# Two-layer decoder step with paged key caches, top-k attention and feed-forward

A Trainium2 kernel in Tile, and a series of changes to it. Each change is traced through the code, then its result is given.

The kernel carries 256 prompt tokens and 64 sample tokens, held transposed, through two layers of attention and feed-forward work. `Stream` loads weight chunks into `raw`, splits them into high and low parts in `hl`, and TensorE accumulates three products per block in `acc`; a job's `epi` function then takes the sums out of PSUM. Other work, such as the index scores, the top-k selection and the bias tables, is written as generators that `Lanes` resumes at fixed rates each time `run` calls `steps()`. Large activations share the four slots of the `big` pool, and scratch tiles rotate by tag. The order of accesses to one tile follows from the order in which the code emits them, and a tile's slot comes free when all of its accesses are done.

## The inputs

The reference program's inputs, by name, type and shape:

~~~text
x_prompt: float32 [1, 256, 2048]
x_sample: float32 [8, 8, 2048]
cache_k_a: float32 [1, 160, 128, 4, 128]
cache_v_a: float32 [1, 160, 128, 4, 128]
cache_kidx_a: float32 [1, 160, 128, 64]
cache_k_b: float32 [8, 2048, 4, 128]
cache_v_b: float32 [8, 2048, 4, 128]
state_ffn: float32 [2, 8, 2, 5504]
page_table: int32 [8, 16]
a_w_in: float32 [1, 2048, 4176]
a_w_o: float32 [1, 2048, 2048]
a_kn_g: float32 [1, 64]
a_kn_b: float32 [1, 64]
b_w_kv: float32 [2048, 1024]
b_w_q: float32 [1, 2048, 6144]
b_w_o: float32 [1, 2048, 2048]
ffn_w_up: float32 [2, 2048, 11008]
ffn_conv_w: float32 [2, 3, 5504]
ffn_conv_b: float32 [2, 5504]
ffn_w_down: float32 [2, 5504, 2048]
ln_g: float32 [2, 2, 2048]
ln_b: float32 [2, 2, 2048]
rel_bias: float32 [32, 16]
~~~

## The kernel

This version passes the check below. Parts that the changes do not touch are left out, as marked.

~~~python
from contextlib import ExitStack
import concourse.bass as bass
import concourse.tile as tile
from concourse import mybir
from concourse._compat import with_exitstack
F = mybir.dt.float32
FR = mybir.dt.float32r
BF = mybir.dt.bfloat16
F16 = mybir.dt.float16
I32 = mybir.dt.int32
AF = mybir.ActivationFunctionType
OP = mybir.AluOpType
AX = mybir.AxisListType
NPR = 256
NSM = 64
NT = NPR + NSM
NX = NT + 2
DM = 2048
KD = DM // 128
NH = 16
NKV = 4
HD = 128
DFF = 5504
NF = DFF // 128
PAST = 2048
NEWC = 64
LOGW = PAST + NEWC
TOPK_P = 64
TOPK_S = 256
SCALE = HD ** -0.5
ALPHA = 4.0 ** 0.25
EPS = 1e-5
BIG = 1e38
NEGM = 1e30
TR0 = 2055
TRW = 2312
BW = 1856
TG = ((2, 64), (0, 128), (1, 128))
FGROUPS = [3] + [4] * 10
A_K, A_V, A_QI, A_KI = 2048, 2560, 3072, 4096
class Stream:
# ... lines 42 to 51 left out
    def add(self, job):
        job.first = len(self.chunks)
        for k0 in range(0, job.nk, job.kc):
            for i in range(len(job.cols)):
                self.chunks.append((job, i, k0, min(job.kc, job.nk - k0)))
        job.last = len(self.chunks)
        return job
    def load(self, n):
        job, i, k0, nk = self.chunks[n]
        c0, w = job.cols[i]
        raw = self.raw_p.tile([128, 1024], F, name="raw", tag="raw")
        self.nc.sync.dma_start(
            out=raw[:, :nk * w].rearrange("p (k c) -> p k c", c=w),
            in_=job.w[:, job.k0 + k0:job.k0 + k0 + nk, c0:c0 + w],
        )
        self.raws[n] = raw
    def split(self, n):
# ... lines 69 to 71 left out
        hl = self.hl_p.tile([128, 2, 1024], FR, name="hl", tag="hl")
# ... lines 73 to 79 left out
        self.hls[n] = hl
    def ahead(self):
        n = self.done
        end = len(self.chunks) if self.limit is None else self.limit
        while self.cut < min(n + self.nhl, end):
            if self.loaded == self.cut:
                self.load(self.loaded)
                self.loaded += 1
            self.split(self.cut)
            self.cut += 1
        while self.loaded < min(n + self.nhl + self.nraw, end):
            self.load(self.loaded)
            self.loaded += 1
    def run(self, job, steps, upto=None):
        nc = self.nc
        accs = job.accs
        while self.done < (job.last if upto is None else job.first + upto):
            n = self.done
            self.ahead()
            _, i, k0, nk = self.chunks[n]
            w = job.cols[i][1]
            tiles = [(c, min(128, w - c)) for c in range(0, w, 128)]
            if k0 == 0:
                accs[i] = [self.acc_p.tile([128, 512], F, name="acc", tag="acc") for _ in tiles]
            hl = self.hls.pop(n)
            for (c, cw), acc in zip(tiles, accs[i]):
                for k in range(nk):
                    xh, xl = job.mv(k0 + k)
                    o = k * w + c
                    st, sp = k0 + k == 0, k0 + k == job.nk - 1
                    hi, lo = hl[:, 0, o:o + cw], hl[:, 1, o:o + cw]
                    nx = job.nx
                    nc.tensor.matmul(acc[:cw, :nx], hi, xh, start=st, stop=False)
                    nc.tensor.matmul(acc[:cw, :nx], hi, xl, start=False, stop=False)
                    nc.tensor.matmul(acc[:cw, :nx], lo, xh, start=False, stop=sp)
                    if self.fine and k == 1:
                        steps()
                if c == 0 and len(tiles) > 1:
                    steps()
            self.done += 1
            if k0 + nk == job.nk:
                job.epi(i, accs.pop(i))
            steps()
class Job:
    def __init__(self, w, cols, nk, mv, epi, k0=0, kc=4, on_pool=0, nx=NT):
        self.on_pool, self.accs, self.nx = on_pool, {}, nx
        self.w, self.cols, self.nk, self.mv, self.epi, self.k0, self.kc = w, cols, nk, mv, epi, k0, kc
class Lanes:
    def __init__(self):
        self.lanes = []
    def add(self, gen, rate):
        lane = [gen, rate, 0.0]
        self.lanes.append(lane)
        return lane
    def __call__(self):
        for lane in list(self.lanes):
            lane[2] += lane[1]
            while lane[2] >= 1.0:
                lane[2] -= 1.0
                if next(lane[0], "end") == "end":
                    self.lanes.remove(lane)
                    break
    def drain(self, which=None):
        while any(which is None or x is which for x in self.lanes):
            self()
O1 = (0, 0, 1, 0, 0, 1, 0, 0, 1, 0, 0, 1)
O2 = (0, 1, 0, 0, 1, 0, 0, 1, 0, 0, 0, 0)
LAG = 1
def chain(*gens):
    for g in gens:
        yield from g
# ... lines 151 to 160 left out
):
    nc = tc.nc
    ve, se, te, ge, sy = nc.vector, nc.scalar, nc.tensor, nc.gpsimd, nc.sync
    PS = bass.MemoryType.PSUM
    const = ctx.enter_context(tc.tile_pool(name="const", bufs=1))
    big_p = ctx.enter_context(tc.tile_pool(name="big", bufs=4))
    raw_p = ctx.enter_context(tc.tile_pool(name="raw", bufs=3))
    hl_p = ctx.enter_context(tc.tile_pool(name="hl", bufs=3))
    acc_p = ctx.enter_context(tc.tile_pool(name="acc", bufs=4, space=PS))
    ps_p = ctx.enter_context(tc.tile_pool(name="ps", bufs=3, space=PS))
    o_p = ctx.enter_context(tc.tile_pool(name="o", bufs=1, space=PS))
    dram = ctx.enter_context(tc.tile_pool(name="dram", bufs=1, space=bass.MemoryType.DRAM))
    def big(name, dt=F):
        return big_p.tile([128, KD * NX], dt, name=name, tag="big")
    def ps(name="ps"):
        return ps_p.tile([128, 512], F, name=name, tag="ps")
    def cols3(t, n=NT):
        return t[:, :KD * n].rearrange("p (k n) -> p k n", n=n)
    turn = [0]
    def evac(out, in_):
        turn[0] ^= 1
        if turn[0]:
            se.activation(out=out, in_=in_, func=AF.Copy)
        else:
            ve.tensor_copy(out, in_)
    idf = const.tile([128, 128], F, name="idf")
    idr = const.tile([128, 128], FR, name="idr")
    ones_s = const.tile([128, 128], F, name="ones_s")
    ones_d = const.tile([128, 128], F, name="ones_d")
    sel = const.tile([128, 16, 16, 8], BF, name="sel")
    lnp = const.tile([128, KD, 4], F, name="lnp")
    lnq = const.tile([128, KD, 4], F, name="lnq")
    zero = const.tile([128, 128], F, name="zero")
    epst = const.tile([128, 1], F, name="epst")
    sy.dma_start(out=idf, in_=c_ident)
    ve.tensor_copy(idr, idf)
    ve.memset(ones_s, 1.0 / 128)
    ve.memset(ones_d, 1.0 / DM)
    ve.memset(zero, 0.0)
    ve.memset(epst, EPS)
    ve.tensor_copy(sel, idf.rearrange("p (j q) -> p j q", q=8).unsqueeze(2).to_broadcast([128, 16, 16, 8]))
    S = {"sel2": sel.rearrange("p j h q -> p j (h q)")}
    S["mr"] = sel.rearrange("p j h q -> p (j h q)").bitcast(F)[:, 0:2 * NT].rearrange("p (k n) -> p k n", k=2)
    st = Stream(tc, raw_p, hl_p, acc_p, 3, 3)
    lanes = Lanes()
    def wview(w):
        return w.rearrange("(k p) n -> p k n", p=128)
    def mv_x(k):
        return S["xh"][:, k, :], S["xl"][:, k, :]
    def mv_r(k):
        lo_upto(k + 1)
        return S["rh"][:, k, :], S["rl"][:, k, :]
    def mv_o(k):
        return S["oh"][:, k, 0:NT], S["ol"][:, k, 0:NT]
    xs = [dram.tile([128, 5120], F, name=f"xs{i}") for i in range(2)]
    gsc = [dram.tile([7, 126, 128], F, name=f"gsc{i}") for i in range(2)]
    tb = dram.tile([16, 384], F, name="tb")
    bsa = dram.tile([16, 8, LOGW], F, name="bsa")
    bsb = dram.tile([16, 8, BW], F, name="bsb")
    trd = dram.tile([16, TRW], F, name="trd")
    W_in, W_oa, W_kv, W_q, W_ob = (wview(w) for w in (a_w_in[0], a_w_o[0], b_w_kv, b_w_q[0], b_w_o[0]))
    jobs = {}
    def job(key, *a, **k):
        jobs[key] = st.add(Job(*a, **k))
    for j in range(4):
        job(("qi", j), W_in, [(A_QI + 256 * j, 256)], KD, mv_x, lambda i, t, j=j: epi_qi(j, t))
        if j == 0:
            job("ki", W_in, [(A_KI, 80)], KD, mv_x, lambda i, t: epi_ki(t), kc=8)
    for nm, c0 in (("k", A_K), ("v", A_V)):
        for j in range(2):
            job((nm, j), W_in, [(c0 + 256 * j, 256)], KD, mv_x, lambda i, t, j=j, nm=nm: epi_kv(nm, j, t))
    for j in range(8):
        job(("q", j), W_in, [(256 * j, 256)], KD, mv_x, lambda i, t, j=j: epi_q(j, t), on_pool=1)
    def ffn_jobs(l):
        Wu, Wd = wview(ffn_w_up[l]), wview(ffn_w_down[l])
        def up(f0, n, wide, raw):
            mv, nx = (mv_r, NX) if raw else (mv_x, NT)
            cols = []
            for a in range(0, n, 2):
                w = 128 * min(2, n - a)
                cols += [(128 * (f0 + a), w), (DFF + 128 * (f0 + a), w)]
            if wide:
                job(("up", l, f0, "w"), Wu, cols[:2], KD, mv, lambda i, t, f0=f0: epi_up(l, f0, i, t, raw), nx=nx)
            for a in range(2 if wide else 0, len(cols), 2):
                for i in range(2):
                    job(("up", l, f0, a + i), Wu, [cols[a + i]], KD, mv,
                        lambda _, t, f=f0 + a, i=i: epi_up(l, f, i, t, raw), nx=nx)
        def down(g, f0, n):
            g0 = g - 1 if n > 4 else g
            for p in range(8):
                job(("down", l, g, p), Wd, [(256 * p, 256)], n, lambda k, g=g0: mv_h(g + k // 4, k % 4),
                    lambda i, t, g=g, p=p: epi_down(l, g, p, t), k0=f0)
        f0 = 0
        starts = []
# ... lines 255 to 268 left out
    def wo_jobs(l, W):
        if l:
            job(("wo", l, 0), W, [(0, 256), (256, 256)], KD, mv_o, lambda i, t: epi_wo(l, i, t))
        for p in range(2 * l, 8):
            job(("wo", l, p), W, [(256 * p, 256)], KD, mv_o, lambda i, t, p=p: epi_wo(l, p, t))
    wo_jobs(0, W_oa)
    starts = ffn_jobs(0)
    job("kvb", W_kv, [(0, 256), (256, 256)], KD, mv_r, lambda i, t: epi_kv("kb", i, t), nx=NX)
    for j in range(2):
        job(("vb", j), W_kv, [(512 + 256 * j, 256)], KD, mv_r, lambda i, t, j=j: epi_kv("vb", j, t), nx=NX)
    for hp in range(8):
        for g in range(3):
# ... lines 281 to 283 left out
    ffn_jobs(1)
    def run(key, upto=None):
        st.run(jobs[key], lanes, upto)
    def ln_prepare():
        R, L = S["R"], S["lnpool"]
# ... lines 289 to 291 left out
        sh = L.tile([128, NT], F, name="sh", tag="sh")
# ... lines 293 to 298 left out
    def scale_hi(d):
        se.activation(out=S["rh"][:, d, 0:NT], in_=S["R"][:, d, :], func=AF.Identity,
                      scale=lnp[:, d, S["which"]:S["which"] + 1])
    def scale_lo(d):
        ve.scalar_tensor_tensor(S["rl"][:, d, 0:NT], S["R"][:, d, :], lnp[:, d, S["which"]:S["which"] + 1],
                                S["rh"][:, d, 0:NT].bitcast(F), OP.mult, OP.subtract)
    def scale_gb(d, n):
        gb = lnp.rearrange("p k (b w) -> p k b w", w=2)[:, d:d + n, :, S["which"]]
        hi, lo = S["rh"][:, d:d + n, NT:NX], S["rl"][:, d:d + n, NT:NX]
        ve.tensor_copy(hi, gb)
        ve.tensor_sub(lo, gb, hi.bitcast(F))
# ... lines 310 to 316 left out
    def gen_lo():
        while S["nlo"] < KD:
            lo_upto(S["nlo"] + 1)
            yield
# ... lines 321 to 365 left out
    def ln_scale(d):
        r, w = S["R"][:, d, :], S["which"]
        se.activation(out=r, in_=r, func=AF.Identity, scale=ALPHA, bias=lnq[:, d, 2 + w:3 + w])
# ... lines 369 to 376 left out
    def fix(acc, t):
        if S["stats"] in lanes.lanes:
            lanes.drain(S["stats"])
        uv = const.tile([128, 2], F, name="uv", tag="uv", bufs=4)
# ... lines 381 to 384 left out
    def ln_begin_sums():
        S["s1"] = S["lnpool"].tile([128, NT], F, name="s1", tag="s1")
        S["s2"] = S["lnpool"].tile([128, NT], F, name="s2", tag="s2")
    def ln_tile(d, pool):
        R, L = S["R"], S["lnpool"]
# ... lines 390 to 393 left out
        if pool:
            sq = S["fp"].tile([128, NT], F, name="sq", tag="sq", bufs=3)
# ... lines 396 to 400 left out
    def ln_end():
        R, L = S["R"], S["fp"]
        tk = S["tk"] = L.tile([128, 16], F, name="tk", tag="tk")
        sq = [L.tile([128, NT], F, name="sq", tag="sq", bufs=3) for _ in range(2)]
# ... lines 405 to 408 left out
        pm, S["pv"] = o_p.tile([128, 512], F, name="pm", tag="o"), ps("pv")
# ... lines 410 to 430 left out
    def out_part(c, t, pool):
        n = (128, 128, 64)[t]
        p = pool.tile([128, 512], F, name="yt", tag="acc" if pool is acc_p else "ps")
# ... lines 434 to 480 left out
    def ln_pair(p, pool, out=False):
        if p == 7 and out:
            ln_end()
        else:
            ln_tile(2 * p, pool)
            ln_tile(2 * p + 1, pool)
    def gen_lo_wo():
        for d in range(0, KD, 4):
            yield
            lo_upto(d // 2 + 2)
            yield
# ... lines 492 to 500 left out
    def ffn_begin(l):
        Fp = S["fp"]
        stn = Fp.tile([20, DFF], F, name="stn", tag="wide")
# ... lines 504 to 506 left out
        lnn = Fp.tile([16, TRW], F, name="lnn", tag="trb")[0:4, 0:DM]
        ge.dma_start(out=lnn[0:2], in_=ln_g[l])
        ge.dma_start(out=lnn[2:4], in_=ln_b[l])
        S["stc"] = Fp.tile([128, NF, 20], F, name="stc", tag="stc")
        S["gl"] = Fp.tile([128, 7, 18, 7], F, name="gl", tag="gl")
        ve.memset(S["gl"][:, 6], 0.0)
        S["E"] = [Fp.tile([128, 338], F, name=f"E{i}", tag=f"E{i}") for i in range(4)]
# ... lines 514 to 516 left out
    def ffn_consts(stn, lnn):
# ... lines 518 to 521 left out
        bm = S["fp"].tile([128, 4], F, name="bmean", tag="bmean")
# ... lines 523 to 538 left out
    def epi_up(l, f0, kind, accs, raw):
        Fp = S["fp"]
        for i, acc in enumerate(accs):
# ... lines 542 to 544 left out
            if raw:
                x = Fp.tile([128, NT], F, name="fx", tag="fx", bufs=4)
                v = fix(acc, x)
            xp, xs_ = x[:, 0:256], x[:, 256:320].rearrange("p (b t) -> p b t", t=8)
            if kind == 0:
# ... lines 550 to 558 left out
                c = Fp.tile([128, 336], F, name="c", tag="c", bufs=4)
# ... lines 560 to 564 left out
            else:
                c = S.pop(("c", f))
                h = Fp.tile([128, NT], F, name="h", tag="h", bufs=3)
# ... lines 568 to 578 left out
    def c_sample(c):
        v = c[:, 258:336]
        return bass.AP(v.tensor, v.offset, [list(v.ap[0]), [10, 8], [1, 8]])
    def group_of(f):
        for g, (f0, n) in enumerate(starts):
            if f0 <= f < f0 + n:
                return g, f - f0
    def mv_h(g, k):
        return S["H"][:, g % 2, k, 0, :], S["H"][:, g % 2, k, 1, :]
# ... lines 588 to 604 left out
    def gen_tables_b():
        Fp = S["fp"]
        tr = Fp.tile([16, TRW], F, name="trb", tag="trb")
        ge.tensor_copy(tr[:, 0:8], S["xl"][0:16, KD - 1, 0:8].bitcast(F))
        ge.dma_start(out=tr, in_=trd)
        for q in range(8):
            sb = Fp.tile([16, BW], F, name="sb", tag="sb")
            mk = Fp.tile([16, 1664], F, name="mk", tag="mk")
# ... lines 613 to 624 left out
    def ffn_tails(l):
        gn = S["fp"].tile([126, 7, 128], F, name="gln", tag="wide")
# ... lines 627 to 640 left out
    def ffn(l, mode):
# ... lines 642 to 645 left out
        for key in [k for k in jobs if isinstance(k, tuple) and k[0] in ("up", "down") and k[1] == l]:
# ... lines 647 to 659 left out
            run(key)
        lanes.drain()
        if mode == "out":
            out_end(S["parts"])
# ... lines 664 to 666 left out
        return True
    def epi_ki(accs):
        kit = S["kit"]
        se.activation(out=kit[:80, :], in_=accs[0][:80, :NT], func=AF.Copy)
    def gen_ki():
        I = S["ip"]
        kit = S["kit"]
        p = ps("wh")
        te.matmul(p[:, :64], S["expand"], kit[:, 256:320], start=True, stop=True)
        wsel = S["wsel"]
        ve.memset(wsel, 0.0)
        pv = p[:, :64].rearrange("p (g b q) -> p g b q", g=2, b=4)
        wv = wsel.rearrange("p (g b) m -> p g b m", g=2)
        for b4 in range(4):
            ve.tensor_mul(wv[:, :, b4, 8 * b4:8 * b4 + 8], pv[:, :, b4, :],
                          S["qsel"].unsqueeze(1).to_broadcast([128, 2, 8]))
        p = ps("kin")
        for t in range(3):
            n = min(128, NT - 128 * t)
            te.transpose(p[:n, 80 * t:80 * t + 80], kit[:80, 128 * t:128 * t + n], idf[:80, :80])
        kin = I.tile([128, 3, 80], F, name="kin", tag="kin")
        ve.memset(kin[64:128, 2, :], 0.0)
        ve.tensor_copy(kin[:, 0:2, :], p[:, :160].rearrange("p (t c) -> p t c", c=80))
        ve.tensor_copy(kin[:64, 2, :], p[:64, 160:240])
        yield
        ve.tensor_scalar(S["wi"], kin[:, 0:2, 64:80], 0.25, None, OP.mult)
        ko = I.tile([128, 3, 64], F, name="ko", tag="ko")
        sq = I.tile([128, 3, 64], F, name="ksq", tag="ksq")
        mu = I.tile([128, 3], F, name="mu", tag="mu")
        ve.tensor_reduce(mu, kin[:, :, 0:64], AX.X, OP.add)
        ve.tensor_scalar(mu, mu, 1.0 / 64, None, OP.mult)
        ve.tensor_sub(ko, kin[:, :, 0:64], mu.unsqueeze(2).to_broadcast([128, 3, 64]))
        ve.tensor_mul(sq, ko, ko)
        va = I.tile([128, 3], F, name="va", tag="va")
        ve.tensor_reduce(va, sq, AX.X, OP.add)
        se.activation(out=va, in_=va, func=AF.Sqrt, scale=1.0 / 64, bias=epst)
        ve.reciprocal(va, va)
        ve.tensor_mul(ko, ko, va.unsqueeze(2).to_broadcast([128, 3, 64]))
        ve.tensor_mul(ko, ko, S["kng"][:, 0, :].unsqueeze(1).to_broadcast([128, 3, 64]))
        ve.tensor_add(ko, ko, S["kng"][:, 1, :].unsqueeze(1).to_broadcast([128, 3, 64]))
        sy.dma_start(out=nki_a_p[0, 0].rearrange("(t p) c -> p t c", p=128), in_=ko[:, 0:2, :])
        sy.dma_start(out=nki_a_s[0].rearrange("b q c -> (b q) c"), in_=ko[:64, 2, :])
        khl = I.tile([128, 3, 2, 64], FR, name="khl", tag="khl3")
        ve.tensor_copy(khl[:, :, 0, :], ko)
        ve.tensor_sub(khl[:, :, 1, :], ko, khl[:, :, 0, :].bitcast(F))
        for _ in range(5):
            yield
        p = ps("kit")
        for t in range(3):
            n = min(128, NT - 128 * t)
            te.transpose(p[:, 128 * t:128 * t + n].bitcast(FR), khl[:n, t].rearrange("p s c -> p (s c)"), idr[:n, :n])
        se.activation(out=S["kitr"], in_=p[:, :NT], func=AF.Copy)
        yield
    def epi_qi(j, accs):
        for i, acc in enumerate(accs):
            for s in range(2):
                h = 2 * (2 * j + i) + s
                src = acc[64 * s:64 * s + 64]
                parts = [(S["qh"][0], S["ql"][0], src[:, 0:256], lambda t: t[:, h, :]),
                         (S["qh"][1], S["ql"][1], src[:, 256:320].rearrange("p (b q) -> p b q", q=8),
                          lambda t: t[:, :, h, :])]
                for th, tl, x, at in parts:
                    for d in (s, 1 - s):
                        se.activation(out=at(th[64 * d:64 * d + 64]), in_=x, func=AF.Copy)
                    for d in (s, 1 - s):
                        ve.tensor_sub(at(tl[64 * d:64 * d + 64]), x, at(th[64 * s:64 * s + 64]).bitcast(F))
    def gen_idx_prompt(h):
        p = ps("is")
        for t in range(2):
            o = p[:, 256 * t:256 * t + 256]
            te.matmul(o, S["qh"][0][:, h, 128 * t:128 * t + 128], S["kitr"][:, 0:256], start=True, stop=False)
            te.matmul(o, S["ql"][0][:, h, 128 * t:128 * t + 128], S["kitr"][:, 0:256], start=False, stop=True)
        tmp = S["ip"].tile([128, 512], F, name="rl", tag="rl", bufs=4)
        se.activation(out=tmp, in_=p, func=AF.Relu, scale=0.125)
        for t in range(2):
            a, x, w = S["scp"][:, t, :], tmp[:, 256 * t:256 * t + 256], S["wi"][:, t, h:h + 1]
            if h == 0:
                ve.tensor_scalar(a, x, w, None, OP.mult)
            else:
                ve.scalar_tensor_tensor(a, x, w, a, OP.mult, OP.add)
        yield
    def kidx_load(b, u):
        t = S["ip"].tile([128, 512], F, name="kx", tag="kx", bufs=4)
# ... lines 750 to 754 left out
    def gen_idx_sample():
        I = S["ip"]
# ... lines 757 to 761 left out
        for n in range(len(order) + 3):
            while nload < min(n // 2 + 4, len(loads)):
                kidx_load(*loads[nload])
                nload += 1
            if n < len(order):
                b, u, v = order[n]
                kx = S["kx", b, u][:, 256 * v:256 * v + 256]
                hl = I.tile([128, 4, 2, 64], FR, name="khl", tag="khl", bufs=3)
                xv = kx.rearrange("p (k c) -> p k c", c=64)
                se.activation(out=hl[:, :, 0, :], in_=xv, func=AF.Copy)
                (ve, ge)[n % 2].tensor_sub(hl[:, :, 1, :], xv, hl[:, :, 0, :].bitcast(F))
                st1[n] = hl
            if 0 <= n - 1 < len(order):
# ... lines 775 to 778 left out
                kt = I.tile([128, 512], FR, name="kis", tag="kis", bufs=3)
                evac(kt, p)
                st2[n - 1] = kt
            if 0 <= n - 2 < len(order):
# ... lines 783 to 787 left out
                tmp = I.tile([128, 512], F, name="rl", tag="rl", bufs=4)
                se.activation(out=tmp, in_=p, func=AF.Relu, scale=0.125)
                st2["t", n - 2] = tmp
            if 0 <= n - 3 < len(order) and n % 2 == 0:
                if (n - 4) % 16 == 0:
                    sc = o_p.tile([128, 512], F, name="sc", tag="o")
# ... lines 794 to 807 left out
        sc = o_p.tile([128, 512], F, name="sc", tag="o")
        pend = {}
        for n in range(9):
            if n < 8:
# ... lines 812 to 815 left out
                tmp = I.tile([128, 512], F, name="rl", tag="rl", bufs=4)
# ... lines 817 to 829 left out
        yield
    def gen_topk_prompt():
        w, m = S["pw"], S["p01"]
        ve.tensor_mul(w[:, 0:128], S["scp"][:, 0, 0:128], m[:, 0:128])
        ve.tensor_mul(w[:, 128:384], S["scp"][:, 1, :], m[:, 128:384])
        am = S["am"]
        tc.keep_in_program_order(ve.tensor_scalar(am, m, BIG, -BIG, OP.mult, OP.add))
        ve.tensor_add(w, w, am)
        yield
        m8 = S["m8"]
        for _ in range(TOPK_P // 8):
            for a, b in ((0, 128), (128, 384)):
                ve.max(m8, w[:, a:b])
                ve.match_replace(w[:, a:b], m8, w[:, a:b], -3e38)
            yield
        ve.tensor_scalar(am, w, -2.5e38, None, OP.is_le)
        ve.tensor_mul(am, am, m)
        ve.tensor_scalar(am, am, NEGM, -NEGM, OP.mult, OP.add)
        yield
    def gen_topk_sample():
# ... lines 850 to 852 left out
        T = S["tk"]
        cnt, nn, sg, k2, v, c, ok = T["cnt"], T["nn"], T["sg"], T["k2"], T["v"], T["c"], T["ok"]
        def count(x, thr, op):
            ve.tensor_scalar(junk, x, thr, 0.0, op, OP.add, accum_out=cnt)
        def both(m):
            p = ps("pc")
            te.matmul(p[:, 0:1], m, cnt, start=True, stop=True)
            return p[:, 0:1]
# ... lines 861 to 897 left out
    def epi_kv(kind, j, accs):
        for i, acc in enumerate(accs):
            kv = 2 * j + i
            if kind == "kb" and "fp_end" in S:
                begin_b()
            if kind in ("k", "kb"):
                t = S["ktn"][:, kv, :]
            else:
                n, tag, bufs = (512, "krb", 4) if kind == "vb" else (NT, "vt", 2)
                t = S["kvp"].tile([128, n], F, name="vt", tag=tag, bufs=bufs)[:, :NT]
            if kind in ("k", "v"):
                se.activation(out=t, in_=acc[:, :NT], func=AF.Copy)
            else:
                x = S["lnpool"].tile([128, NT], F, name="fx", tag=("sh", "s1", "s2")[kv % 3])
                v = fix(acc, x)
                se.activation(out=t, in_=x, func=AF.Identity, bias=v)
            lanes.add(gen_kv(kind, kv, t), 1.0)
# ... lines 915 to 931 left out
    def epi_q(j, accs):
        for i, acc in enumerate(accs):
            h = 2 * j + i
            se.activation(out=S["qp"][:, h, :], in_=acc[:, 0:256], func=AF.Copy)
            ve.tensor_copy(S["qs"][:, :, h, :], acc[:, 256:320].rearrange("p (b q) -> p b q", q=8))
    def backwards(x):
        (p, n), (step, m) = [list(a) for a in x.ap]
        return bass.AP(x.tensor, x.offset + step * (m - 1), [[p, n], [-step, m]])
    def tt_load(h, eng):
        t = S["hp"].tile([128, 256], F, name="tt", tag="tt", bufs=2)
        v = tb[h]
        eng.dma_start(out=t, in_=bass.AP(v.tensor, v.offset + 1, [[1, 128], [1, 256]]))
        return t
    def logits(out, p, bias, mx):
        ve.tensor_tensor_reduce(out, p, bias, SCALE, -3e38, OP.add, OP.max, mx)
    def gen_head_a(h):
# ... lines 948 to 952 left out
        lb = Hp.tile([128, 384], F, name="lb", tag="lb")
# ... lines 954 to 959 left out
        lp = Hp.tile([128, 384], F, name="lp", tag="lp", bufs=2)
        nm = Hp.tile([128, 2], F, name="nm", tag="nm", bufs=2)
        sm = Hp.tile([128, 2], F, name="sm", tag="sm", bufs=2)
# ... lines 963 to 973 left out
    def prompt_pv(lp, kv, h, done=None):
# ... lines 975 to 977 left out
        pt = S["hp"].tile([128, 384], F, name="ptp", tag="ptp", bufs=1)
# ... lines 979 to 988 left out
    def put_o(src, at):
        if "oh" not in S:
            se.activation(out=at(S["ot"]), in_=src, func=AF.Copy)
            return
        se.activation(out=at(S["oh"]), in_=src, func=AF.Copy)
        ve.tensor_sub(at(S["ol"]), src, at(S["oh"]).bitcast(F))
# ... lines 995 to 1001 left out
    def split_o(at):
        se.activation(out=at(S["oh"]), in_=at(S["ot"]), func=AF.Copy)
        ve.tensor_sub(at(S["ol"]), at(S["ot"]), at(S["oh"]).bitcast(F))
    KA = cache_k_a[0].rearrange("n (s k) g d -> (n s) (k g d)", k=2)
    VA = cache_v_a[0].rearrange("n (s k) g d -> (n s) (k g d)", k=4)
    VA2 = cache_v_a[0].rearrange("n (s k) g d -> (n s) (k g d)", k=2)
    def a_load(kind, n):
        if kind == "kr":
            b, t2 = divmod(n, 8)
            if n % (6 + 3) < 6:
                t = S["wp"].tile([128, 1024], F, name=kind, tag=kind, bufs=6)
            else:
                t = raw_p.tile([128, 1024], F, name=kind, tag="raw")
            src, ix = KA if b < 8 else VA2, S["i2"][:, min(b, 7), t2:t2 + 1]
        else:
            b, t2 = divmod(n, 4) if n < 28 else (7, 3)
            if n % (3 + 1):
                t = hl_p.tile([128, 2048], F, name=kind, tag="hl")
            else:
                t = S["wp"].tile([128, 2048], F, name=kind, tag="vx", bufs=1)
# ... lines 1022 to 1025 left out
    def a_ahead(kind, upto):
        while S["n" + kind] < min(upto, 64 + 6 if kind == "kr" else 28 + 1):
            a_load(kind, S["n" + kind])
            S["n" + kind] += 1
# ... lines 1030 to 1054 left out
    def a_keys(b):
        pend = None
        for tq in range(4):
            kt = S["kta"][tq % 2]
            for half in range(2):
                kr = S["kr", 8 * b + 2 * tq + half]
                for gg in range(2):
                    p = acc_p.tile([128, 512], F, name="acc", tag="acc")
# ... lines 1063 to 1079 left out
    def a_values(b):
# ... lines 1081 to 1083 left out
        o = o_p.tile([128, 512], F, name="oa", tag="o")
        pts = {}
        for i in range(7):
# ... lines 1087 to 1093 left out
            if 1 <= i <= 5:
                s = i - 1
                p = ps("pt")
                if s < 4:
                    for t in range(4):
                        te.transpose(p[:, 128 * t:128 * t + 128], lg[:, 512 * s + 128 * t:512 * s + 128 * t + 128], idf)
                    pt = S["wp"].tile([128, 512], F, name="pta", tag="pta", bufs=2)
# ... lines 1101 to 1120 left out
        on = S["wp"].tile([128, 128], F, name="on", tag="on", bufs=2)
# ... lines 1122 to 1127 left out
    def gen_head_b(hp, i):
# ... lines 1129 to 1132 left out
        bm = Hp.tile([128, 3, 256], F, name="bm", tag="bm")
# ... lines 1134 to 1136 left out
        lp = Hp.tile([128, 3, 384], F, name="lpb", tag="lpb")
        mx = Hp.tile([128, 2, 3], F, name="mxb", tag="mxb", bufs=2)
        nm = Hp.tile([128, 2], F, name="nm", tag="nm", bufs=2)
        sm = Hp.tile([128, 2], F, name="sm", tag="sm", bufs=2)
# ... lines 1141 to 1159 left out
    def epi_qb(hp, g, accs):
        if hp % 2 == 0 and g == 0:
            S["qbs", hp // 2] = S["bp"].tile([128, 3, 8, 4, 8], F, name="qbs", tag="qbs", bufs=2)
# ... lines 1163 to 1166 left out
    KVB = {"k": cache_k_b, "v": cache_v_b}
# ... lines 1168 to 1176 left out
    def unit_b(kv, bg):
        B = S["bp"]
        lg, sm, nm = S["lgb"], S["smb"], S["nmb"]
        bmb = S["w4"][:, 0:2048]
        mx = B.tile([128, 5], F, name="mxu", tag="mxu", bufs=2)
# ... lines 1182 to 1192 left out
        def mm4(out, g, rhs):
            for b in range(4):
                te.matmul(out[32 * b:32 * b + 32], qs[:, g, 4 * bg + b, :], rhs(b), start=True, stop=True,
                          tile_position=(0, 32 * b))
# ... lines 1197 to 1211 left out
        def load_k(n):
            if n < len(loads):
                seg, b = loads[n]
                t = B.tile([128, 4, 128], F, name="krb", tag="krb", bufs=4)
                b_load(t, "k", seg, 4 * bg + b, kv, kv == bg == 0)
                raws[n] = t
        vts = {}
        def load_v(seg):
            if seg == 2 and kv == NKV - 1 and bg:
                vts[seg] = [B.tile([128, 4, 128], F, name="krb", tag="krb", bufs=4) for _ in range(4)]
            else:
                t = B.tile([128, 4, 4, 128], F, name="vtb", tag="vtb", bufs=2)
# ... lines 1224 to 1228 left out
        for n, (seg, b) in enumerate(loads):
# ... lines 1230 to 1236 left out
            kt = B.tile([128, 512], F, name="ktb", tag="ktb", bufs=5)
# ... lines 1238 to 1246 left out
        su = B.tile([128, 4], F, name="su", tag="su", bufs=2)
        for i, (a, e) in enumerate(((1536, 1856), (0, 512), (512, 1024), (1024, 1536))):
            se.activation(out=lg[:, a:e], in_=lg[:, a:e], func=AF.Exp, bias=nm, accum_out=su[:, i:i + 1])
            if i == 1:
                ve.tensor_add(lg[:, 384:512], lg[:, 384:512], lg[:, 1536:1664])
# ... lines 1252 to 1257 left out
        o = o_p.tile([128, 512], F, name="ob", tag="o")
        pend = None
        segs = [(0, 0, 4), (1, 512, 4), (2, 1024, 4), (3, 1664, 1)]
        for i in range(5):
            if i < 4:
                seg, c0, nt = segs[i]
                p = ps("pt")
                if seg < 3:
                    for t in range(nt):
                        te.transpose(p[:, 128 * t:128 * t + 128], lg[:, c0 + 128 * t:c0 + 128 * t + 128], idf)
                    pt = B.tile([128, 512], F, name="ptb", tag="ptb", bufs=2)
                    evac(pt[:, 0:128 * nt], p[:, 0:128 * nt])
                else:
                    te.transpose(p[:64, 0:128], lg[:, c0:c0 + 64], idf)
                    pt = S["ptn"]
                    evac(pt[:64], p[:64, 0:128])
# ... lines 1274 to 1285 left out
        on = B.tile([128, 128], F, name="onb", tag="onb", bufs=1)
        ve.tensor_scalar(on, o[:, 0:128], sm[:, 0:1], None, OP.mult)
        yield
        p = ps("ot")
        te.transpose(p[:, 0:128], on, idf)
        put_o(p[:, 0:128].rearrange("p (b r q) -> p r b q", b=4, r=4),
              lambda t: t[:, 4 * kv:4 * kv + 4, 256 + 32 * bg:288 + 32 * bg].rearrange("p r (b q) -> p r b q", q=8))
        yield
    pa = ExitStack()
    ap_ = pa.enter_context(tc.tile_pool(name="ap", bufs=1))
    setup = ExitStack()
    sp = setup.enter_context(tc.tile_pool(name="setup", bufs=1))
    xn = [sp.tile([128, DM], F, name=f"xn{i}") for i in range(3)]
    xsf = x_sample.rearrange("b q n -> (b q) n")
    def x_load(c):
        a, b = 512 * c, 512 * c + 512
        sy.dma_start(out=xn[0][:, a:b], in_=x_prompt[0, 0:128, a:b])
        se.dma_start(out=xn[1][:, a:b], in_=x_prompt[0, 128:256, a:b])
        sy.dma_start(out=xn[2][:64, a:b], in_=xsf[:, a:b])
        if c < 3:
            st.load(c)
            st.loaded = c + 1
    for c in range(4):
        x_load(c)
    pt = ap_.tile([128, 8], I32, name="pt")
    io = ap_.tile([128, 1], I32, name="io")
# ... lines 1312 to 1314 left out
    iof = ap_.tile([128, 8], F, name="iof")
    S["rb"] = const.tile([128, 16], F, name="rb")
    rb = S["rb"][0:32]
    se.dma_start(out=rb, in_=rel_bias)
    S["xh"], S["xl"] = cols3(big("xh", FR)), cols3(big("xl", FR))
    for nm in ("qh", "ql"):
        t = big(nm, FR)
        S[nm] = [t[:, 0:4096].rearrange("p (h n) -> p h n", n=256),
                 t[:, 4096:5120].rearrange("p (b h q) -> p b h q", b=8, h=16)]
    x32 = [sp.tile([128, 4, NT], F, name=f"x32{c}") for c in range(4)]
    def warm(n):
        p = o_p.tile([128, 512], F, name="warm", tag="o")
        for _ in range(n):
            te.matmul(p[:, 0:128], ones_s, ones_s, start=True, stop=True)
    def x_chunk(c):
        for i in range(4):
            k = 4 * c + i
            p = ps("xt")
            for t in range(3):
                n = min(128, NT - 128 * t)
                te.transpose(p[:, 128 * t:128 * t + n], xn[t][:n, 128 * k:128 * k + 128], idf[:n, :n])
            x = x32[c][:, i, :]
            se.activation(out=x, in_=p[:, :NT], func=AF.Copy)
            ve.tensor_copy(S["xh"][:, k, :], x)
            ve.tensor_sub(S["xl"][:, k, :], x, S["xh"][:, k, :].bitcast(F))
    def x_store(c):
        se.dma_start(out=xs[0][:, 4 * c * NT:4 * (c + 1) * NT], in_=x32[c].rearrange("p k n -> p (k n)"))
    warm(10)
    for c in range(4):
        x_chunk(c)
        if c == 0:
            warm(4)
        if c:
            run(("qi", 0), c)
        if c == 1:
            tc.keep_in_program_order(ve.tensor_scalar(rb, rb, 1.0 / SCALE, None, OP.mult))
    run(("qi", 0))
    for c in range(4):
        x_store(c)
    def gen_tables():
        I = S["ip"]
        tr = I.tile([16, TRW], F, name="tr", tag="tr")
        for c in range(0, TRW, 512):
            n = min(512, TRW - c)
            oh = I.tile([32, 512], F, name="oneh", tag="oneh", bufs=2)
            se.dma_start(out=oh[:, :n], in_=c_onehot[:, c:c + n])
            yield
            p = ps("tr")
            te.matmul(p[:16, :n], rb, oh[:, :n], start=True, stop=True)
            se.activation(out=tr[:, c:c + n], in_=p[:16, :n], func=AF.Copy)
        near = I.tile([32, 512], F, name="oneh", tag="oneh", bufs=2)[0:16, 0:384]
        ve.tensor_copy(near, backwards(tr[:, 1800:2184]))
        for _ in range(4):
            yield
        sy.dma_start(out=trd, in_=tr)
        sy.dma_start(out=tb, in_=near)
        for q in range(8):
            sy.dma_start(out=bsa[:, q, 0:2048], in_=tr[:, 7 - q:2055 - q])
            sy.dma_start(out=bsa[:, q, 2048:2112].rearrange("h (b t) -> h b t", t=8),
                         in_=tr[:, TR0 - q:TR0 + 8 - q].unsqueeze(1).to_broadcast([16, 8, 8]))
            yield
    setup.close()
    S["ktn"] = ap_.tile([128, NKV, NT], F, name="ktn")
    S["vn"] = ap_.tile([128, 2, 512], F, name="vn")
    S["vns"] = ap_.tile([128, 512], F, name="vns")
    S["ms"] = ap_.tile([128, 1088], BF, name="ms")
    S["am"] = ap_.tile([128, 384], F, name="am")
    S["p01"] = ap_.tile([128, 384], F, name="p01")
    lg1 = ap_.tile([128, LOGW], F, name="lg1")
    S["i8"] = ap_.tile([128, 8, 2], I32, name="i8")
    S["i4"] = ap_.tile([128, 8, 4], I32, name="i4")
    S["i2"] = ap_.tile([128, 8, 8], I32, name="i2")
    S["pair"] = ap_.tile([128, 128], F16, name="pair")
    S["carry"] = ap_.tile([128, 128], F16, name="carry")
    S["tk"] = {n: ap_.tile([128, 1], d, name=n) for n, d in
               (("cnt", F16), ("nn", F), ("sg", F), ("k2", F), ("v", I32), ("c", I32), ("ok", I32), ("vf", F))}
    S["m8"] = ap_.tile([128, 8], F, name="m8")
# ... lines 1392 to 1396 left out
    for t in range(2):
        a, b = 64 * t, 64 * (1 - t)
        ve.tensor_copy(S["pair"][a:a + 64, a:a + 64], idf[a:a + 64, a:a + 64])
        ve.tensor_copy(S["pair"][a:a + 64, b:b + 64], idf[a:a + 64, a:a + 64])
    ve.memset(S["carry"], 0.0)
    ve.tensor_copy(S["carry"][0:64, 64:128], idf[0:64, 0:64])
    ii = ExitStack()
    ip = S["ip"] = S["kvp"] = ii.enter_context(tc.tile_pool(name="ip", bufs=1))
    def gen_rows(name, n):
        if name == "i8":
            tc.keep_in_program_order(ve.tensor_single_scalar(io, io, 7, OP.bitwise_and))
        for s in range(n):
            i = ve.tensor_scalar(iof[:, n - 1:n], io, float(n), float(s), OP.mult, OP.add)
            tc.keep_in_program_order(i)
            i = ve.tensor_scalar(S[name][:, :, s], pt, 8.0 * n, iof[:, n - 1:n], OP.mult, OP.add)
            tc.keep_in_program_order(i)
            yield
    S["kit"] = ip.tile([128, NT], F, name="kit")
    S["kitr"] = ip.tile([128, NT], FR, name="kitr")
    S["wsel"] = ip.tile([128, 8, 32], F, name="wsel")
    S["wi"] = ip.tile([128, 2, 16], F, name="wi")
    S["expand"] = ip.tile([128, 128], F, name="expand")
    S["qsel"] = ip.tile([128, 8], F, name="qsel")
    S["kng"] = ip.tile([128, 2, 64], F, name="kng")
    S["new01"] = ip.tile([128, 64], F, name="new01")
    S["kn"] = ip.tile([128, 2, 512], F, name="kn")
    S["kns"] = ip.tile([64, 512], F, name="kns")
# ... lines 1424 to 1428 left out
    ve.memset(S["kit"], 0.0)
    run("ki")
    for _ in gen_rows("i8", 2):
        pass
    lanes.add(gen_tables(), 0.5)
    keys = lanes.add(gen_ki(), 1.0)
    run(("qi", 1))
    lanes.drain(keys)
    heads = lanes.add(chain(*[gen_idx_prompt(h) for h in range(8)]), 1.0)
    run(("qi", 2))
    lanes.drain(heads)
    lanes.add(chain(*[gen_idx_prompt(h) for h in range(8, 12)]), 0.5)
    run(("qi", 3))
    lanes.drain()
    lanes.add(chain(*[gen_idx_prompt(h) for h in range(12, 16)]), 1.0)
    run(("k", 0), 2)
    lanes.drain()
    lanes.add(gen_topk_prompt(), 0.5)
    lanes.add(chain(gen_rows("i2", 8), gen_rows("i4", 4)), 0.5)
    lanes.add(gen_idx_sample(), 1.4)
    for nm in ("k", "v"):
        for j in range(2):
            run((nm, j))
    lanes.drain()
    ii.close()
    pw = ExitStack()
    wp = S["wp"] = S["hp"] = pw.enter_context(tc.tile_pool(name="wp", bufs=1))
    qt = big("qt")
    S["qp"] = qt[:, 0:4096].rearrange("p (h n) -> p h n", n=256)
    S["qs"] = qt[:, 4096:5120].rearrange("p (b h q) -> p b h q", b=8, h=16)
    S["qsf"] = qt[:, 4096:5120].rearrange("p (b m) -> p b m", b=8)
    S["w4"] = big("w4")
    S["lg"] = [S["w4"][:, 2112:4224], lg1]
    S["sm"] = [wp.tile([128, 1], F, name=f"sma{i}") for i in range(2)]
    S["nm"] = [wp.tile([128, 1], F, name=f"nma{i}") for i in range(2)]
    S["mx"] = [wp.tile([128, 5], F, name=f"mxa{i}") for i in range(2)]
    S["sums"] = [wp.tile([128, 5], F, name=f"sua{i}") for i in range(2)]
    S["ptn"] = wp.tile([128, 128], F, name="ptn")
    ve.memset(S["ptn"], 0.0)
    S["nring"] = {"kr": 6 + 3, "vr": 3 + 1}
    st.limit = jobs["q", 7].last
    S["nkr"] = S["nvr"] = 0
    st.fine = True
    lanes.add(gen_topk_sample(), 0.285)
    bsr = bsa.rearrange("h q s -> (h q) s")
    sy.dma_start(out=S["w4"][:, 2048:2112], in_=bsr[:, 2048:2112])
    def gen_bias(i):
        t = raw_p.tile([128, 1024], F, name="raw", tag="raw")
        sy.dma_start(out=t, in_=bsr[:, 1024 * i:1024 * i + 1024])
        for a in range(0, 64, 16):
            yield
            ge.tensor_copy(S["w4"][:, 0:2048].rearrange("p (t a) -> p t a", t=16)[:, :, 64 * i + a:64 * i + a + 16],
                           t.rearrange("p (a t) -> p t a", t=16)[:, :, a:a + 16])
    for j in range(8):
        if j in (1, 4):
            lanes.add(gen_bias(j // 4), 1.0)
        if j == 2:
            a_ahead("kr", 6)
            a_ahead("vr", 1)
        run(("q", j))
    lanes.drain()
    st.fine = False
    S["ot"] = cols3(big("ot"))
    kta = big("kta")
    S["kta"] = [kta[:, 2048 * i:2048 * i + 2048].rearrange("p (g t a) -> p g t a", g=4, t=4) for i in range(2)]
    heads = chain(*[gen_head_a(h) for h in range(NH)])
    a_ahead("kr", 6 + 3)
    a_ahead("vr", 3 + 1)
# ... lines 1497 to 1526 left out
    def ln_begin(l):
        pf = S["pf"] = ExitStack()
        S["lnpool"] = pf.enter_context(tc.tile_pool(name=f"ln{l}", bufs=1))
    def mixer_begin(l):
        R = big("R")
# ... lines 1532 to 1541 left out
    def mixer_end(l):
        pf = S["pf"]
        S["fp"] = pf.enter_context(tc.tile_pool(name=f"fp{l}", bufs=1))
# ... lines 1545 to 1571 left out
    def begin_b():
# ... lines 1573 to 1576 left out
        bp = S["bp"] = S["hp"] = S["kvp"] = pb.enter_context(tc.tile_pool(name="bp", bufs=1))
        S["ktn"] = bp.tile([128, NKV, NT], F, name="ktn2")
        S["vn"] = bp.tile([128, 2, 512], F, name="vn2")
        S["vns"] = bp.tile([128, 512], F, name="vns2")
        ve.memset(S["vns"], 0.0)
        S["pmb"] = bp.tile([128, 3, 256], F, name="pmb")
        S["snwb"] = bp.tile([128, 2, 192], F, name="snwb")
        S["lgb"] = bp.tile([128, BW], F, name="lgb")
        S["smb"] = bp.tile([128, 1], F, name="smb")
        S["nmb"] = bp.tile([128, 1], F, name="nmb")
        S["ptn"] = bp.tile([128, 128], F, name="ptnb")
# ... lines 1588 to 1627 left out
_INS = ['x_prompt', 'x_sample', 'cache_k_a', 'cache_v_a', 'cache_kidx_a', 'cache_k_b', 'cache_v_b', 'state_ffn',
        'page_table', 'a_w_in', 'a_w_o', 'a_kn_g', 'a_kn_b', 'b_w_kv', 'b_w_q', 'b_w_o', 'ffn_w_up', 'ffn_conv_w',
        'ffn_conv_b', 'ffn_w_down', 'ln_g', 'ln_b', 'rel_bias']
_OUTS = [(1, 256, 2048), (8, 8, 2048), (1, 1, 256, 4, 128), (1, 1, 256, 4, 128), (1, 1, 256, 64),
# ... lines 1632 to 1674 left out
_CONSTS = ["c_ident", "c_onehot", "c_expand", "c_qsel", "c_p01", "c_pmaskb", "c_smaskb", "c_snewb", "c_new01"]
def kernel(**inputs):
# ... lines 1677 to 1684 left out
    for name in _INS + _CONSTS:
        a = _np.ascontiguousarray(inputs[name])
        arrays[f"in_{name}_dram"] = a
        args.append(nc.dram_tensor(f"in_{name}_dram", a.shape, _mybir.dt.from_np(a.dtype), kind="ExternalInput").ap())
    for i, shape in enumerate(_OUTS):
        args.append(nc.dram_tensor(f"out_{i}_dram", shape, _mybir.dt.float32, kind="ExternalOutput").ap())
# ... lines 1691 to 1695 left out
~~~

## The check

Each version is built for the chip and then run in the instruction-level simulator with its race detector on. The run must end, and the outputs must be finite and agree with the reference within bounds. A version can fail by a data race (a PSUM bank conflict among them), a semaphore race, a deadlock, NaN or inf, wrong values, a read of memory that it has not written, or a refusal by the build. The simulator fills memory that was never written with NaN and refuses most reads of bytes that still belong to an earlier tile. Tile gives a tile its slot at its first write; tiles of one tag take their slots in the order in which the code first writes them, while other ready work may be reordered; a deadlock over slots is found when the kernel is built.

## Change 1, to the kernel above

~~~diff
--- before.py
+++ after.py
@@ -222,10 +222,9 @@
     jobs = {}
     def job(key, *a, **k):
         jobs[key] = st.add(Job(*a, **k))
+    job("ki", W_in, [(A_KI, 80)], KD, mv_x, lambda i, t: epi_ki(t), kc=8, on_pool=2)
     for j in range(4):
         job(("qi", j), W_in, [(A_QI + 256 * j, 256)], KD, mv_x, lambda i, t, j=j: epi_qi(j, t))
-        if j == 0:
-            job("ki", W_in, [(A_KI, 80)], KD, mv_x, lambda i, t: epi_ki(t), kc=8)
     for nm, c0 in (("k", A_K), ("v", A_V)):
         for j in range(2):
             job((nm, j), W_in, [(c0 + 256 * j, 256)], KD, mv_x, lambda i, t, j=j, nm=nm: epi_kv(nm, j, t))
@@ -709,8 +708,8 @@
         khl = I.tile([128, 3, 2, 64], FR, name="khl", tag="khl3")
         ve.tensor_copy(khl[:, :, 0, :], ko)
         ve.tensor_sub(khl[:, :, 1, :], ko, khl[:, :, 0, :].bitcast(F))
-        for _ in range(5):
-            yield
+        yield
+        yield
         p = ps("kit")
         for t in range(3):
             n = min(128, NT - 128 * t)
@@ -718,6 +717,8 @@
         se.activation(out=S["kitr"], in_=p[:, :NT], func=AF.Copy)
         yield
     def epi_qi(j, accs):
+        if j == 0:
+            lanes.drain(store)
         for i, acc in enumerate(accs):
             for s in range(2):
                 h = 2 * (2 * j + i) + s
@@ -1317,43 +1318,27 @@
     rb = S["rb"][0:32]
     se.dma_start(out=rb, in_=rel_bias)
     S["xh"], S["xl"] = cols3(big("xh", FR)), cols3(big("xl", FR))
-    for nm in ("qh", "ql"):
-        t = big(nm, FR)
-        S[nm] = [t[:, 0:4096].rearrange("p (h n) -> p h n", n=256),
-                 t[:, 4096:5120].rearrange("p (b h q) -> p b h q", b=8, h=16)]
-    x32 = [sp.tile([128, 4, NT], F, name=f"x32{c}") for c in range(4)]
+    x32 = cols3(big("x32"))
     def warm(n):
         p = o_p.tile([128, 512], F, name="warm", tag="o")
         for _ in range(n):
             te.matmul(p[:, 0:128], ones_s, ones_s, start=True, stop=True)
-    def x_chunk(c):
-        for i in range(4):
-            k = 4 * c + i
-            p = ps("xt")
-            for t in range(3):
-                n = min(128, NT - 128 * t)
-                te.transpose(p[:, 128 * t:128 * t + n], xn[t][:n, 128 * k:128 * k + 128], idf[:n, :n])
-            x = x32[c][:, i, :]
-            se.activation(out=x, in_=p[:, :NT], func=AF.Copy)
-            ve.tensor_copy(S["xh"][:, k, :], x)
-            ve.tensor_sub(S["xl"][:, k, :], x, S["xh"][:, k, :].bitcast(F))
-    def x_store(c):
-        se.dma_start(out=xs[0][:, 4 * c * NT:4 * (c + 1) * NT], in_=x32[c].rearrange("p k n -> p (k n)"))
-    warm(10)
-    for c in range(4):
-        x_chunk(c)
-        if c == 0:
+    warm(9)
+    for k in range(KD):
+        if k == 4:
             warm(4)
-        if c:
-            run(("qi", 0), c)
-        if c == 1:
-            tc.keep_in_program_order(ve.tensor_scalar(rb, rb, 1.0 / SCALE, None, OP.mult))
-    run(("qi", 0))
-    for c in range(4):
-        x_store(c)
+        p = ps("xt")
+        for t in range(3):
+            n = min(128, NT - 128 * t)
+            te.transpose(p[:, 128 * t:128 * t + n], xn[t][:n, 128 * k:128 * k + 128], idf[:n, :n])
+        se.activation(out=x32[:, k, :], in_=p[:, :NT], func=AF.Copy)
+        ve.tensor_copy(S["xh"][:, k, :], x32[:, k, :])
+        (ge if k % 8 == 2 else ve).tensor_sub(S["xl"][:, k, :], x32[:, k, :], S["xh"][:, k, :].bitcast(F))
+    st.ahead()
     def gen_tables():
         I = S["ip"]
         tr = I.tile([16, TRW], F, name="tr", tag="tr")
+        tc.keep_in_program_order(ve.tensor_scalar(rb, rb, 1.0 / SCALE, None, OP.mult))
         for c in range(0, TRW, 512):
             n = min(512, TRW - c)
             oh = I.tile([32, 512], F, name="oneh", tag="oneh", bufs=2)
@@ -1430,18 +1415,21 @@
     run("ki")
     for _ in gen_rows("i8", 2):
         pass
+    def gen_store():
+        for a in range(0, KD, 4):
+            sy.dma_start(out=xs[0][:, a * NT:(a + 4) * NT], in_=x32[:, a:a + 4, :].rearrange("p k n -> p (k n)"))
+            yield
+        for nm in ("qh", "ql"):
+            t = big(nm, FR)
+            S[nm] = [t[:, 0:4096].rearrange("p (h n) -> p h n", n=256),
+                     t[:, 4096:5120].rearrange("p (b h q) -> p b h q", b=8, h=16)]
+        yield
+    store = lanes.add(gen_store(), 0.75)
+    lanes.add(gen_ki(), 0.5)
     lanes.add(gen_tables(), 0.5)
-    keys = lanes.add(gen_ki(), 1.0)
-    run(("qi", 1))
-    lanes.drain(keys)
-    heads = lanes.add(chain(*[gen_idx_prompt(h) for h in range(8)]), 1.0)
-    run(("qi", 2))
-    lanes.drain(heads)
-    lanes.add(chain(*[gen_idx_prompt(h) for h in range(8, 12)]), 0.5)
-    run(("qi", 3))
-    lanes.drain()
-    lanes.add(chain(*[gen_idx_prompt(h) for h in range(12, 16)]), 1.0)
-    run(("k", 0), 2)
+    for j in range(4):
+        run(("qi", j))
+        lanes.add(chain(*[gen_idx_prompt(4 * j + i) for i in range(4)]), 0.5)
     lanes.drain()
     lanes.add(gen_topk_prompt(), 0.5)
     lanes.add(chain(gen_rows("i2", 8), gen_rows("i4", 4)), 0.5)
~~~

The change runs `ki` before `qi`, moves `x32` into the `big` pool, and creates `qh` and `ql` in a `gen_store` lane. Two things are to be checked: whether the four `big` slots serve `xh`, `xl`, `x32`, `qh` and `ql`, with every store of `x32` issued before `ql` is first written, and whether `gen_ki` writes `kitr` before `gen_idx_prompt` first reads it.

Each `qi` chunk calls `steps()` twice, after its first 128-column block and at its end; `st.fine = True` comes later. `("qi", 0)` has four chunks, and `epi_qi` runs before the eighth call, so seven precede it. At rate 0.75, `gen_store` resumes in calls 2, 3, 4, 6 and 7: four stores of `x32`, then the setting of `S["qh"]` and `S["ql"]`. `lanes.drain(store)` makes call 8, which ends that lane. `xh`, `xl` and `x32` hold three `big` slots and `qh` takes the fourth. `ql` is written next. All readers of `x32`, stores included, stand earlier in the code and need nothing from `epi_qi`, so that slot comes free for `ql`.

`gen_ki` at 0.5 resumes in every second call. Three resumptions end at the three yields before `p = ps("kit")`, and the fourth, in call 8, writes `kitr`. Call 9 closes `("qi", 0)`. The lane of heads 0 to 3 is added then, and at 0.5 it first resumes in call 11. The write of `kitr` precedes its first read.

Verdict: it passes the check.

Result: the version passed the check.

## Change 2, on top of change 1

~~~diff
--- before.py
+++ after.py
@@ -1297,17 +1297,10 @@
     setup = ExitStack()
     sp = setup.enter_context(tc.tile_pool(name="setup", bufs=1))
     xn = [sp.tile([128, DM], F, name=f"xn{i}") for i in range(3)]
-    xsf = x_sample.rearrange("b q n -> (b q) n")
-    def x_load(c):
-        a, b = 512 * c, 512 * c + 512
-        sy.dma_start(out=xn[0][:, a:b], in_=x_prompt[0, 0:128, a:b])
-        se.dma_start(out=xn[1][:, a:b], in_=x_prompt[0, 128:256, a:b])
-        sy.dma_start(out=xn[2][:64, a:b], in_=xsf[:, a:b])
-        if c < 3:
-            st.load(c)
-            st.loaded = c + 1
-    for c in range(4):
-        x_load(c)
+    for c in range(0, DM, 512):
+        sy.dma_start(out=xn[0][:, c:c + 512], in_=x_prompt[0, 0:128, c:c + 512])
+        se.dma_start(out=xn[1][:, c:c + 512], in_=x_prompt[0, 128:256, c:c + 512])
+        sy.dma_start(out=xn[2][:64, c:c + 512], in_=x_sample.rearrange("b q n -> (b q) n")[:, c:c + 512])
     pt = ap_.tile([128, 8], I32, name="pt")
     io = ap_.tile([128, 1], I32, name="io")
     ge.iota(io, [[0, 1]], base=0, channel_multiplier=1)
~~~

The change replaces `x_load`, which also started three weight loads through `st.load(c)`, with a loop that loads only `xn`. Two things are to be checked: whether the loop writes every part of `xn` that the transposes read, and whether `st.ahead()`, starting with nothing loaded, fills `raw` in chunk order for `ki` and `qi` before `split` reads each chunk.

The loop takes `c` through 0, 512, 1024 and 1536. Each trip writes 512 columns of 128 rows of `xn[0]`, of 128 rows of `xn[1]` and of 64 rows of `xn[2]`, so all 2048 columns are covered. The transposes read `xn[t][:n, 128 * k:128 * k + 128]` for k from 0 to 15, and `n = min(128, NT - 128 * t)` is 128, 128 and 64. No row or column is read that the loop leaves unwritten.

Chunks 0 and 1 belong to `ki` and use 8 × 80 = 640 columns of `raw`; chunks 2 to 5 belong to `("qi", 0)` and use 4 × 256 = 1024, the full width. `st.ahead()` enters with nothing loaded. Its first loop finds `self.loaded == self.cut` for chunks 0, 1 and 2 and emits load, then split, for each. The three splits fill three fresh `hl` slots, so none of them waits for a slot. Loads 3, 4 and 5 follow, each into a `raw` slot that one of those splits frees. In `run("ki")`, chunk 3 is split only after the matmuls of chunk 0 are emitted. Each split therefore reads a chunk already loaded.

Verdict: it passes the check.

Result: the version passed the check.

## Change 3, to the kernel above

~~~diff
--- before.py
+++ after.py
@@ -1440,10 +1440,7 @@
     lanes.add(chain(*[gen_idx_prompt(h) for h in range(8, 12)]), 0.5)
     run(("qi", 3))
     lanes.drain()
-    lanes.add(chain(*[gen_idx_prompt(h) for h in range(12, 16)]), 1.0)
-    run(("k", 0), 2)
-    lanes.drain()
-    lanes.add(gen_topk_prompt(), 0.5)
+    lanes.add(chain(*[gen_idx_prompt(h) for h in range(12, 16)], gen_topk_prompt()), 0.5)
     lanes.add(chain(gen_rows("i2", 8), gen_rows("i4", 4)), 0.5)
     lanes.add(gen_idx_sample(), 1.4)
     for nm in ("k", "v"):
~~~

The change joins the last four `gen_idx_prompt` heads and `gen_topk_prompt` into one lane that runs beside `gen_idx_sample`, without the partial run of `("k", 0)` and its drain. Two things are to be checked: whether `scp` holds all sixteen heads when `gen_topk_prompt` reads it, and whether the `rl` and `ps` slots that the two index generators share are always released without a circular wait.

`epi_qi` writes heads 4j to 4j + 3, so after `run(("qi", 3))` all sixteen are in `qh` and `ql`. `lanes.drain(heads)` completes the score steps of heads 0 to 7, and the `lanes.drain()` after `("qi", 3)` those of 8 to 11. `chain` then exhausts heads 12 to 15 before it enters `gen_topk_prompt`. The `scalar_tensor_tensor` of head 15 on `scp` is thus emitted before the `tensor_mul` that reads `scp`, and all sixteen heads are summed there.

`rl` has four slots. A prompt head writes its tile with one `activation` and emits both readers before its `yield`; they need only `wi`, `scp` and that tile. It never carries an unread tile across a lane switch. `gen_idx_sample` keeps tiles for the branch with `n % 2 == 0`, which every second iteration reaches, so two wait and a third is written just before it. One slot of four remains for the prompt head. The `ps` tiles are read by `activation` or `evac` in the step that uses them, so all three slots return without later code. No circle of waits can form.

Verdict: it passes the check.

Result: the version passed the check.

## Change 4, on top of change 2

~~~diff
--- before.py
+++ after.py
@@ -708,8 +708,8 @@
         khl = I.tile([128, 3, 2, 64], FR, name="khl", tag="khl3")
         ve.tensor_copy(khl[:, :, 0, :], ko)
         ve.tensor_sub(khl[:, :, 1, :], ko, khl[:, :, 0, :].bitcast(F))
-        yield
-        yield
+        for _ in range(5):
+            yield
         p = ps("kit")
         for t in range(3):
             n = min(128, NT - 128 * t)
~~~

The change raises from two to five the yields in `gen_ki` between the `khl` split and the transposes that produce `kitr`. Two things are to be checked: whether `gen_ki`, at its lane rate of 0.5, still writes `kitr` before the first `gen_idx_prompt` reads it, and whether the `ps` tile `kit` still gets a slot among the tiles of the other lanes.

With five yields, `gen_ki` stops at the yield after `kin` in its first resumption and at the five new yields in resumptions 2 to 6. Only the seventh transposes `khl` and writes `S["kitr"]`. At rate 0.5 that is call 14 of the lanes. `run(("qi", 0))` makes seven calls before `epi_qi`, `lanes.drain(store)` makes call 8, which ends `gen_store`, and the closing `steps()` is call 9. The lane of heads 0 to 3 is added then, also at 0.5. Call 10, inside `("qi", 1)`, gives it half a step, and call 11 resumes `gen_idx_prompt(0)`.

By call 11 `gen_ki` has been resumed five times and stands at the fourth of its five yields. The matmuls of head 0 read `S["kitr"][:, 0:256]`, yet no instruction emitted so far writes `kitr`. `ip` was opened after `setup.close()`, so its bytes may still belong to a `setup` tile such as `xn`, or were never written. Head 1 follows in call 13, still before the write.

The `kit` tile is not at fault: the `ps` tiles of `gen_ki`, `gen_tables` and `gen_idx_prompt` are read in the resumption that writes them. The read of unwritten `kitr` is refused, and its scores would be wrong.

Verdict: it reads memory that it has not written, or goes out of bounds.

Result: the version read memory that it had not written, or went out of bounds.

~~~text
RuntimeError: Attempt to read data for sbuf tensor kitr_322 (id: 56) accessed memory that's potentially conflicting with
  - xn0_108 (line 1299, id: 15)
~~~

## Change 5, on top of change 2

~~~diff
--- before.py
+++ after.py
@@ -717,8 +717,6 @@
         se.activation(out=S["kitr"], in_=p[:, :NT], func=AF.Copy)
         yield
     def epi_qi(j, accs):
-        if j == 0:
-            lanes.drain(store)
         for i, acc in enumerate(accs):
             for s in range(2):
                 h = 2 * (2 * j + i) + s
~~~

The change removes from `epi_qi` the `lanes.drain(store)` call made when `j == 0`. Two things are to be checked: whether the steps taken before the first `epi_qi` carry `gen_store` through the `x32` stores to the point where `S["qh"]` and `S["ql"]` are set, and whether `gen_ki` still writes `kitr` before the first `gen_idx_prompt` reads it.

`("qi", 0)` has four chunks of two 128-column blocks. `run` calls `steps()` after the first block and at the end of each chunk, and it calls `job.epi` before the last of these eight calls. Seven calls precede `epi_qi`. `gen_store` gains 0.75 a call, 5.25 in all, and is resumed in calls 2, 3, 4, 6 and 7. The first four resumptions issue the stores of `x32` for `a` of 0, 4, 8 and 12. The fifth sets `S["qh"]` and `S["ql"]` and stops at the last `yield`, which has no work after it. `epi_qi` finds both names set, and the slot that `ql` needs from `x32` waits only on accesses already emitted.

`gen_ki` gains 0.5 a call. Its first three resumptions end at its first three yields, and the fourth writes `kitr`. That is call 8, the `steps()` that closes `("qi", 0)`. The lane of heads 0 to 3 is added after it, reaches a full step in call 10 and only there reads `kitr`. The write is two calls ahead of the read.

Verdict: it passes the check.

Result: the version passed the check.
